# A change to a kernel

A Trainium2 kernel in Tile. Each change is traced through the code before it is run; then its result is given, and at the end why.

## The inputs

From the reference program:

~~~python
D_MODEL = 1024
BATCH = 1
SEQ = 512
DEPTH = 2
MEM_LEN = 256
BLOCK_Q = 128
H_A = 8
DH_A = 64
DC_A = 128
H_IDX = 8
DH_IDX = 64
TOPK_MAX = 256
H_SB = 8
DH_SB = 64
C_CONV = 512
CONV_W = 3
W_A = H_A * DH_A
W_SB = H_SB * DH_SB
W_BRANCH = 512
N_BRANCH = 3
H_X = 4
DH_X = 128
D_FF = 2816
N_BUCKETS = 32
MAX_DISTANCE = 128
DN_ALPHA = (2 * DEPTH) ** 0.25
DN_BETA = (8 * DEPTH) ** -0.25
LN_EPS = 1e-5
N_LN = 4
SPLITS = (W_A, DC_A, H_IDX * DH_IDX, DH_IDX, H_IDX, W_SB, W_SB, W_SB,
          C_CONV, C_CONV, C_CONV, D_MODEL, D_MODEL, D_MODEL)
P_TOTAL = sum(SPLITS)
kernel_name = "hybrid_dsa_stickbreak_shortconv_gated"
_drawn_inputs = setup_inputs
def setup_inputs(seed: int = 0) -> dict:
    key = jax.random.key(seed)
    ks = jax.random.split(key, 20)
    n = jax.random.normal
    f32 = jnp.float32
    return {
        "x": n(ks[0], (BATCH, SEQ, D_MODEL), f32),
        "mem": n(ks[1], (BATCH, MEM_LEN, D_MODEL), f32),
        "ln_g": 1.0 + 0.01 * n(ks[2], (DEPTH, N_LN, D_MODEL), f32),
        "ln_b": 0.01 * n(ks[3], (DEPTH, N_LN, D_MODEL), f32),
        "ffn_w_in": n(ks[4], (DEPTH, 2, D_MODEL, 2 * D_FF), f32) * D_MODEL ** -0.5,
        "ffn_w_out": n(ks[5], (DEPTH, 2, D_FF, D_MODEL), f32) * (D_FF ** -0.5 * DN_BETA),
        "w_mix_in": n(ks[6], (DEPTH, D_MODEL, P_TOTAL), f32) * D_MODEL ** -0.5,
        "b_gate": 0.01 * n(ks[7], (DEPTH, N_BRANCH, D_MODEL), f32),
        "kv_norm_g": 1.0 + 0.01 * n(ks[8], (DEPTH, DC_A), f32),
        "w_uk": n(ks[9], (DEPTH, H_A, DH_A, DC_A), f32) * DH_A ** -0.5,
        "w_uv": n(ks[10], (DEPTH, H_A, DC_A, DH_A), f32) * DC_A ** -0.5,
        "conv_w": n(ks[11], (DEPTH, CONV_W, C_CONV), f32) * CONV_W ** -0.5,
        "w_branch": n(ks[12], (DEPTH, N_BRANCH, W_BRANCH, D_MODEL), f32) * W_BRANCH ** -0.5,
        "w_mix_out": n(ks[13], (DEPTH, D_MODEL, D_MODEL), f32) * (D_MODEL ** -0.5 * DN_BETA),
        "xa_wq": n(ks[14], (DEPTH, D_MODEL, H_X * DH_X), f32) * D_MODEL ** -0.5,
        "xa_wkv": n(ks[15], (DEPTH, D_MODEL, 2 * H_X * DH_X), f32) * D_MODEL ** -0.5,
        "xa_wo": n(ks[16], (DEPTH, H_X * DH_X, D_MODEL), f32) * ((H_X * DH_X) ** -0.5 * DN_BETA),
        "rel_bias": 0.1 * n(ks[17], (N_BUCKETS, H_A), f32),
    }
def setup_inputs(seed=0):
    import zlib
    import numpy as np
    out = dict(_drawn_inputs(seed))
    spreads = {}
    factors = {'b_gate': 8.0, 'kv_norm_g': 8.0, 'rel_bias': 8.0}
    for name, (base, spread) in spreads.items():
        noise = np.random.default_rng([zlib.crc32(name.encode()), seed]).standard_normal(out[name].shape)
        drawn = base * np.exp(spread * noise) if base else spread * noise
        out[name] = __import__('jax').numpy.asarray(drawn.astype(out[name].dtype))
    for name, factor in factors.items():
        out[name] = (out[name] * factor).astype(out[name].dtype)
    return out
~~~

## The kernel

This version passes the check below.

~~~python
import math
from contextlib import ExitStack
import concourse.bass as bass
import concourse.tile as tile
from concourse import mybir
from concourse._compat import with_exitstack
F32 = mybir.dt.float32
F32R = mybir.dt.float32r
AF = mybir.ActivationFunctionType
OP = mybir.AluOpType
AX = mybir.AxisListType
DEPTH, S, D, M = 2, 512, 1024, 256
DFF = 2816
NJ = DFF // 128
NT = S // 128
KD = D // 128
H = 8
HX = 4
EPS = 1e-5
ALPHA = (2 * DEPTH) ** 0.25
IDX_SCALE = (8 ** -0.5) * (64 ** -0.5)
TOPK = 128
FAR = 1e30
LOW = 1e38
TAKEN = -3e38
CUT = -2e38
SKEW = 384
@with_exitstack
def trunk_kernel(ctx: ExitStack, tc: tile.TileContext, x_in, xt_in, mem_in, ln_g, ln_b, ffn_in, ffn_out,
                 mix_in, b_gate, kv_g, w_u, conv_w, branch, mix_out, xa_q, xa_k, xa_v, xa_o,
                 rel_bias, onehot, out):
    nc = tc.nc
    V, A, G, PE = nc.vector, nc.scalar, nc.gpsimd, nc.tensor
    consts = ctx.enter_context(tc.tile_pool(name="consts", bufs=1))
    big = ctx.enter_context(tc.tile_pool(name="big", bufs=1))
    wp = ctx.enter_context(tc.tile_pool(name="wp", bufs=1))
    ar = ctx.enter_context(tc.tile_pool(name="ar", bufs=1))
    small = ctx.enter_context(tc.tile_pool(name="small", bufs=8))
    psum = ctx.enter_context(tc.tile_pool(name="psum", bufs=1, space=bass.MemoryType.PSUM))
    dram = ctx.enter_context(tc.tile_pool(name="dram", bufs=1, space=bass.MemoryType.DRAM))
    NBUF = {"A": 28, "B": 14, "C": 8, "D": 4, "T": 4, "G": 3}
    NBANK = {"Z": 2, "O": 2, "X": 2, "P": 2}
    def sb(tag, dt=F32, shape=(128, 512)):
        return ar.tile(list(shape), dt, name=f"a{tag}", tag=tag, bufs=NBUF[tag])
    def pair(tag, shape=(128, 512)):
        return sb(tag, F32R, shape), sb(tag, F32R, shape)
    def bank(tag, shape=(128, 512)):
        return psum.tile(list(shape), F32, name=f"p{tag}", tag=tag, bufs=NBANK[tag])
    def sm(n=1, tag="s1"):
        return small.tile([128, n], F32, name=tag, tag=tag, bufs=8 if tag in ("mx", "sums", "m8") else 4)
    def f(ap):
        return ap.bitcast(F32)
    def mm3(o, lhs, rhs, start, stop, late_rhs=False):
        lh, ll = lhs
        rh, rl = rhs
        PE.matmul(o, lh, rh, start=start, stop=False)
        if late_rhs:
            PE.matmul(o, ll, rh, start=False, stop=False)
            PE.matmul(o, lh, rl, start=False, stop=stop)
        else:
            PE.matmul(o, lh, rl, start=False, stop=False)
            PE.matmul(o, ll, rh, start=False, stop=stop)
    def split(dst, src):
        h, l = dst
        A.copy(h, src)
        V.tensor_sub(l, src, f(h))
    def cut(hl, *idx):
        return tuple(t[idx] for t in hl)
    def wst(n=1024):
        return wp.tile([128, 1152], F32, name="wst", tag="wst", bufs=3)[:, :n]
    def load_unit(src):
        st = wst()
        nc.sync.dma_start(st, src)
        return st
    def unit_pieces(src, n):
        st = wst()
        hl = [wp.tile([128, 1024], F32R, name=t, tag=t, bufs=4) for t in ("wh", "wl")]
        for i in range(n):
            c = (slice(None), slice(i * 1024 // n, (i + 1) * 1024 // n))
            nc.sync.dma_start(st[c], src[c])
            split(cut(hl, *c), st[c])
            yield hl
    def unit(src, ahead=3000):
        with tc.high_priority(offset=ahead):
            st = load_unit(src)
            h = wp.tile([128, 1024], F32R, name="wh", tag="wh", bufs=4)
            l = wp.tile([128, 1024], F32R, name="wl", tag="wl", bufs=4)
            A.copy(h, st)
            V.tensor_sub(l, st, f(h))
        return h, l
    ident = consts.tile([128, 128], F32, name="ident")
    G.memset(ident, 0.0)
    G.affine_select(out=ident, in_=ident, pattern=[[-1, 128]], compare_op=OP.not_equal, fill=1.0,
                    base=0, channel_multiplier=1)
    lowmask = consts.tile([128, 128], F32, name="lowmask")
    G.memset(lowmask, 0.0)
    G.affine_select(out=lowmask, in_=lowmask, pattern=[[-1, 128]], compare_op=OP.is_ge, fill=LOW,
                    base=0, channel_multiplier=1)
    neghalf = consts.tile([128, 4], F32, name="neghalf")
    G.memset(neghalf, -0.5)
    bg = consts.tile([128, DEPTH, 3, KD], F32, name="bg")
    nc.gpsimd.dma_start(bg, b_gate)
    G.tensor_scalar(bg, bg, 0.5, None, op0=OP.mult)
    cw = consts.tile([128, DEPTH, 3, 4], F32, name="cw")
    nc.gpsimd.dma_start(cw, conv_w)
    kvg = consts.tile([128, DEPTH, 128], F32, name="kvg")
    nc.gpsimd.dma_start(kvg, bass.AP(tensor=kv_g.tensor, offset=kv_g.offset,
                                     ap=[[0, 128], [128, DEPTH], [1, 128]]))
    X = {}
    def load_x():
        for tb in range(NT):
            for hf in range(2):
                X[tb, hf] = sb("A")
                nc.scalar.dma_start(X[tb, hf], x_in[tb * 128:(tb + 1) * 128, hf * 512:(hf + 1) * 512])
    xT = {}
    def new_xT():
        xT["h"] = big.tile([128, KD, S], F32R, name="xTh", tag="xTh")
        xT["l"] = big.tile([128, KD, S], F32R, name="xTl", tag="xTl")
    xr = {}
    def build_xT(tb, tag="X", raw=False):
        for c2 in range(2):
            p = bank(tag, (128, 4, 128))
            for i in range(4):
                PE.transpose(p[:, i, :], X[tb, c2][:, i * 128:(i + 1) * 128], ident)
            s = (slice(None), slice(4 * c2, 4 * c2 + 4), slice(tb * 128, (tb + 1) * 128))
            split((xT["h"][s], xT["l"][s]), p)
            for kp in (2 * c2, 2 * c2 + 1) if raw else ():
                if tb % 2 == 0:
                    xr[tb // 2, kp] = sb("A", shape=(128, 2, 256))
                A.copy(xr[tb // 2, kp][:, :, tb % 2 * 128:tb % 2 * 128 + 128], p[:, kp % 2 * 2:kp % 2 * 2 + 2, :])
    def proj(ps, w, t0=0, n=S):
        for k in range(KD):
            mm3(ps[:, t0:t0 + n], cut(w, slice(None), slice(k * 128, (k + 1) * 128)),
                (xT["h"][:, k, t0:t0 + n], xT["l"][:, k, t0:t0 + n]), k == 0, k == KD - 1)
    def proj_first(blocks):
        for t0 in (0, 256):
            for ps, w in blocks:
                proj(ps, w, t0, 256)
    vdr = dram.tile([H, 128, SKEW], F32, name="vdr")
    vrow = dram.tile([H, SKEW], F32, name="vrow")
    def bias_rows():
        oh = sb("T")[:32, :SKEW]
        nc.gpsimd.dma_start(oh, onehot)
        ohr = sb("T", F32R)[:32, :SKEW]
        V.tensor_copy(ohr, oh)
        rb = sb("T")[:32, :128]
        G.memset(rb, 0.0)
        nc.gpsimd.dma_start(rb[:, :H], rel_bias)
        rbs = cut(pair("G"), slice(0, 32), slice(0, 128))
        split(rbs, rb)
        p = bank("X")
        for i in range(2):
            PE.matmul(p[:, :SKEW], rbs[i], ohr, start=i == 0, stop=i == 1)
        t = sb("T")
        A.copy(t[:H, :SKEW], p[:H, :SKEW])
        far = sm(1, "far")
        V.tensor_copy(far[:H], t[:H, 0:1])
        V.tensor_scalar(t[:H, :SKEW], t[:H, :SKEW], far[:H], -1.0, op0=OP.subtract, op1=OP.mult)
        nc.gpsimd.dma_start(vrow, t[:H, :SKEW])
        nc.gpsimd.dma_start(vdr, vrow[:, None, :].to_broadcast([H, 128, SKEW]))
    def ln_load(l, i):
        gb = []
        for src in (ln_g, ln_b):
            for hf in range(2):
                t = sb("T")
                nc.scalar.dma_start(t, bass.AP(tensor=src.tensor, offset=src.offset + (l * 4 + i) * D + hf * 512,
                                               ap=[[0, 128], [1, 512]]))
                gb.append(t)
        return gb
    def resid(tb, hf, ps, coef, st):
        V.scalar_tensor_tensor(X[tb, hf], ps, coef, X[tb, hf], op0=OP.mult, op1=OP.add)
        V.bn_stats(st[:, hf, :], X[tb, hf])
    def layer_norm(tb, st, gb, final, tag="X", raw=False):
        mv = sm(2, "mv")
        V.bn_aggr(mv, st)
        rs = sm(1, "rs")
        G.tensor_scalar(rs, mv[:, 1:2], EPS / (ALPHA * ALPHA), None, op0=OP.add)
        G.tensor_tensor(rs, rs, neghalf[:, :1], op=OP.pow)
        for hf in range(2):
            c = slice(hf * 512, (hf + 1) * 512)
            V.scalar_tensor_tensor(X[tb, hf], X[tb, hf], mv[:, 0:1], gb[hf], op0=OP.subtract, op1=OP.mult)
            V.scalar_tensor_tensor(X[tb, hf], X[tb, hf], rs, gb[2 + hf], op0=OP.mult, op1=OP.add)
            if final:
                nc.scalar.dma_start(out[tb * 128:(tb + 1) * 128, c], X[tb, hf])
        if not final:
            build_xT(tb, tag, raw)
    def out_blocks(lhs, src, coef, l, i):
        nu = len(lhs) // 2
        gb = ln_load(l, i)
        new_xT()
        ws = [[unit(src(hf, u)) for u in range(nu)] for hf in range(2)]
        for tb in range(NT):
            st = small.tile([128, 2, 6], F32, name="st", tag="st", bufs=6)
            for hf in range(2):
                acc = bank("PZOX"[tb])
                for j in range(2 * nu):
                    mm3(acc, cut(lhs[j], slice(None), slice(tb * 128, (tb + 1) * 128)),
                        cut(ws[hf][j // 2], slice(None), slice(j % 2 * 512, (j % 2 + 1) * 512)),
                        j == 0, j == 2 * nu - 1)
                resid(tb, hf, acc, coef, st)
            layer_norm(tb, st, gb, False, "XPOX"[tb], True)
    def out_product(n, lhs_of, src, coef, l, i, hold, final=False, raw=False):
        lhs = []
        nu = n // 2
        sts = [small.tile([128, 2, 6], F32, name="st", tag="st", bufs=6) for _ in range(NT)]
        def step(acc, tb, u, w):
            for i2 in range(2):
                j = 2 * u + i2
                mm3(acc, cut(lhs[j], slice(None), slice(tb * 128, (tb + 1) * 128)),
                    cut(w, slice(None), slice(i2 * 512, (i2 + 1) * 512)), j == 0, j == n - 1)
        for hf in range(2):
            if hf == 1:
                gb = ln_load(l, i)
            accs = [bank("ZZOO"[tb]) for tb in range(NT)]
            held = []
            for u in range(nu):
                w = unit(src(hf, u))
                if hf == 0:
                    lhs += [lhs_of(2 * u), lhs_of(2 * u + 1)]
                if hf == 1 and u >= nu - hold:
                    held.append((u, w))
                    continue
                for tb in range(NT):
                    step(accs[tb], tb, u, w)
            if hf == 1 and not final:
                new_xT()
            for tb in range(NT):
                for u, w in held:
                    step(accs[tb], tb, u, w)
                resid(tb, hf, accs[tb], coef, sts[tb])
                if hf == 1:
                    layer_norm(tb, sts[tb], gb, final, "PXXX"[tb], raw)
    def token_sums():
        T = [[pair("B" if i < 3 or kp == 0 else "C", (128, 2, 256)) for kp in range(2)] for i in range(4)]
        t = [[sb("A", shape=(128, 2, 256)) for _ in range(2)] for _ in range(4)]
        for i in range(4):
            for kp in range(2):
                x11, x12, x21, x22 = xr[0, kp], xr[1, kp], xr[0, 2 + kp], xr[1, 2 + kp]
                if i == 0:
                    V.tensor_sub(t[0][kp], x11, x12)
                elif i == 1:
                    V.scalar_tensor_tensor(t[1][kp], t[0][kp], -1.0, x22, op0=OP.mult, op1=OP.subtract)
                elif i == 2:
                    V.tensor_sub(t[2][kp], x22, x12)
                else:
                    V.scalar_tensor_tensor(t[3][kp], t[1][kp], -1.0, x21, op0=OP.mult, op1=OP.subtract)
                split(T[i][kp], t[i][kp])
        xr.clear()
        return T
    def weight_sums(src_a, src_b):
        with tc.high_priority(offset=3000):
            lo, hi = (slice(None), slice(0, 512)), (slice(None), slice(512, 1024))
            a = load_unit(src_a)
            b = load_unit(src_b)
            b1 = b[hi]
            wa, s12, s34 = ([wp.tile([128, 1024], F32R, name=t, tag=t, bufs=4) for t in ("wh", "wl")]
                            for _ in range(3))
            split(wa, a)
            s1, s3 = sb("T"), sb("T")
            V.tensor_add(s1, b[lo], b[hi])
            V.tensor_add(s3, a[lo], b[lo])
            s2, s4 = sb("T"), sb("T")
            V.tensor_add(s2, s1, a[lo])
            split(cut(s12, *hi), s2)
            split(cut(s12, *lo), s1)
            split(cut(s34, *lo), s3)
            V.tensor_add(s4, a[hi], s2)
            split(cut(s34, *hi), s4)
            w22 = pair("D")
            split(w22, b1)
        return {"11": cut(wa, *lo), "12": cut(wa, *hi), "22": w22, "s1": cut(s12, *lo), "s2": cut(s12, *hi),
                "s3": cut(s34, *lo), "s4": cut(s34, *hi)}
    def glu(j, pa, pb, gT):
        t = sb("G")
        A.activation(t, pa, AF.Silu)
        gT.append(sb("A" if j < 20 else "C"))
        V.tensor_mul(gT[j], pb, t)
    def ffn(l, k, final=False, pre=None):
        gT = []
        first = []
        for j in range(2):
            for ab in range(2):
                first.append((bank("PZ"[j]), pre.pop(0) if pre else unit(ffn_in[l, k, j, ab])))
        T = token_sums()
        proj_first(first)
        for j in range(2):
            glu(j, first[2 * j][0], first[2 * j + 1][0], gT)
        def plain(j, tag):
            ps = []
            for ab in range(2):
                w = unit(ffn_in[l, k, j, ab])
                ps.append(bank(tag))
                proj(ps[-1], w)
            glu(j, ps[0], ps[1], gT)
        def product(o, w, rhs):
            for kb in range(4):
                mm3(o, cut(w, slice(None), slice(kb * 128, kb * 128 + 128)), rhs(kb),
                    kb == 0, kb == 3)
        def quadrant(kh, th):
            return lambda kb: tuple(xT[c][:, 4 * kh + kb, th * 256:th * 256 + 256] for c in "hl")
        def token_sum(i):
            return lambda kb: cut(T[i][kb // 2], slice(None), kb % 2, slice(None))
        plain(2, "P")
        for j in range(3, NJ - 1):
            w = weight_sums(ffn_in[l, k, j, 0], ffn_in[l, k, j, 1])
            p1, p26, p57, p34 = (bank(t, (128, 2, 256)) for t in "PXZO")
            s, t1, t2, t3 = (sb(t, shape=(128, 2, 256)) for t in "CGCG")
            product(p1[:, 0, :], w["11"], quadrant(0, 0))
            A.copy(s[:, 0, :], p1[:, 0, :])
            product(p26[:, 1, :], w["s2"], token_sum(1))
            product(p26[:, 0, :], w["12"], quadrant(1, 0))
            V.tensor_add(t1, p26, s[:, 0:1, :].to_broadcast([128, 2, 256]))
            A.activation(t1[:, 0, :], t1[:, 0, :], AF.Silu)
            product(p57[:, 0, :], w["s1"], token_sum(0))
            product(p57[:, 1, :], w["s3"], token_sum(2))
            V.tensor_add(t2, p57, t1[:, 1:2, :].to_broadcast([128, 2, 256]))
            V.tensor_add(s[:, 1, :], p57[:, 0, :], t2[:, 1, :])
            product(p34[:, 0, :], w["s4"], quadrant(1, 1))
            product(p34[:, 1, :], w["22"], token_sum(3))
            V.tensor_add(t3, p34, t2)
            A.activation(t3[:, 0, :], t3[:, 0, :], AF.Silu)
            gT.append(sb("A" if j < 20 else "C"))
            V.scalar_tensor_tensor(gT[j][:, :256], t3[:, 1, :], -1.0, t1[:, 0, :], op0=OP.mult, op1=OP.mult)
            V.scalar_tensor_tensor(gT[j][:, 256:], s[:, 1, :], -1.0, t3[:, 0, :], op0=OP.mult, op1=OP.mult)
            if l == 0 and k == 0 and j == 6:
                load_x()
        plain(NJ - 1, "X")
        if l == 0 and k == 0:
            bias_rows()
        def parts(j):
            with tc.high_priority(offset=400):
                hl = pair("B" if j < 7 else "C" if j < 10 else "D" if j < 12 else "A")
                split(hl, gT[j])
            return hl
        out_product(NJ, parts, lambda hf, u: ffn_out[l, k, hf, u], 0.5 / ALPHA, l, 3 * k, 4, final,
                    k == 1 and not final)
    xsp = dram.tile([NT, 2, 128, 512], F32, name="xsp")
    def pack_q(tag, ps, t0=0, scale=None):
        out = []
        for hp in range(2):
            t = sb(tag, F32R)
            r, o = slice(hp * 64, hp * 64 + 64), slice(64 - hp * 64, 128 - hp * 64)
            if scale is None:
                A.copy(t[r, t0:], ps[r, t0:])
                V.tensor_sub(t[o, t0:], ps[r, t0:], f(t[r, t0:]))
            else:
                A.activation(t[r, t0:], ps[r, t0:], AF.Copy, scale=scale)
                V.scalar_tensor_tensor(t[o, t0:], ps[r, t0:], scale, f(t[r, t0:]), op0=OP.mult, op1=OP.subtract)
            out.append(t)
        return out
    def pack_k(pk):
        kd = [sb("B", F32R) for _ in range(2)]
        kl = []
        for hp in range(2):
            r = slice(hp * 64, hp * 64 + 64)
            for o in (hp, 1 - hp):
                A.copy(kd[hp][o * 64:o * 64 + 64, :], pk[r, :])
            kl.append(low_rows("B", pk, kd[hp], hp))
        return kd, kl
    def pack_v(pv):
        vr = sb("G")
        A.copy(vr, pv)
        pt = bank("X", (128, 4, 128))
        for b in range(4):
            PE.transpose(pt[:, b, :], vr[:, b * 128:(b + 1) * 128], ident)
        vt = []
        for hp in range(2):
            t = sb("B", F32R, (128, 4, 128))
            r, o = slice(hp * 64, hp * 64 + 64), slice(64 - hp * 64, 128 - hp * 64)
            A.copy(t[:, :, r], pt[:, :, r])
            V.tensor_sub(t[:, :, o], pt[:, :, r], f(t[:, :, r]))
            vt.append(t)
        return vt
    def head_values(vt, y, hp, P, tag):
        r, o = slice(hp * 64, hp * 64 + 64), slice(64 - hp * 64, 128 - hp * 64)
        po = bank("O")
        pT = transposed(P, 0)
        for kb in range(4):
            cur, pT = pT, transposed(P, kb + 1) if kb < 3 else None
            for i in range(2):
                PE.matmul(po[:, kb * 128:], vt[hp][:, kb, :], cur[i], start=kb == 0 and i == 0,
                          stop=kb == 3 and i == 1)
        t = sb(tag)
        A.copy(t[r, :], po[o, :])
        V.tensor_add(t[r, :], po[r, :], t[r, :])
        split(cut(y, r, slice(None)), t[r, :])
    def low_rows(tag, src, high, hp):
        t = sb(tag, F32R)
        r, o = slice(hp * 64, hp * 64 + 64), slice(64 - hp * 64, 128 - hp * 64)
        G.memset(f(t[o, :]), 0.0)
        V.tensor_sub(t[r, :], src[r, :], f(high[r, :]))
        return t
    def dot64(o, q, kd, kl, c0, W):
        PE.matmul(o, q[:, c0:c0 + 128], kd[:, :W], start=True, stop=False)
        PE.matmul(o, q[:, c0:c0 + 128], kl[:, :W], start=False, stop=True)
    def transposed(P, kb):
        n = (4 - kb) * 128
        pt = bank("X")
        for qb in range(kb, 4):
            PE.transpose(pt[:, (qb - kb) * 128:(qb - kb + 1) * 128], P[qb][:, kb * 128:(kb + 1) * 128], ident)
        pT = pair("D")
        split(cut(pT, slice(None), slice(0, n)), pt[:, :n])
        return cut(pT, slice(None), slice(0, n))
    def mixer(l):
        for tb in range(NT):
            for hf in range(2):
                nc.scalar.dma_start(xsp[tb, hf], X[tb, hf])
                del X[tb, hf]
        def block(i, t0=0):
            w = unit(mix_in[l, i])
            ps = bank("P")
            proj(ps, w, t0, S - t0)
            return ps
        first = [(bank(t), unit(mix_in[l, i])) for t, i in (("P", 0), ("P", 1), ("Z", 6), ("Z", 7))]
        proj_first(first)
        yc, ya, yb, acc = [], [], [], {}
        def conv_in(pcc, pch):
            c = sb("G")
            A.copy(c, pcc)
            z = small.tile([128, S + 4], F32, name="zc", tag="zc", bufs=1)
            G.memset(z[:, :2], 0.0)
            V.tensor_mul(z[:, 2:S + 2], pch, c)
            return z
        def conv(j):
            z = z0 if j == 0 else conv_in(block(6 + 3 * j), block(7 + 3 * j))
            y = sb("G")
            A.activation(y, z[:, 2:S + 2], AF.Copy, scale=cw[:, l, 2, j:j + 1])
            V.scalar_tensor_tensor(y, z[:, 1:S + 1], cw[:, l, 1, j:j + 1], y, op0=OP.mult, op1=OP.add)
            V.scalar_tensor_tensor(y, z[:, 0:S], cw[:, l, 0, j:j + 1], y, op0=OP.mult, op1=OP.add)
            pcb = block(8 + 3 * j)
            V.tensor_mul(y, pcb, y)
            yc.append(pair("A"))
            split(yc[j], y)
        z0 = conv_in(first[2][0], first[3][0])
        raw = sb("T")
        A.copy(raw, first[0][0])
        pt = bank("X", (128, 4, 128))
        for b in range(4):
            PE.transpose(pt[:, b, :], raw[:, b * 128:(b + 1) * 128], ident)
        cn = sb("T", shape=(128, 4, 128))
        ss = sm(4, "ss")
        for b in range(4):
            A.activation(cn[:, b, :], pt[:, b, :], AF.Square, accum_out=ss[:, b:b + 1])
        rk = sm(4, "rk")
        G.tensor_scalar(rk, ss, 1.0 / 128, EPS, op0=OP.mult, op1=OP.add)
        G.tensor_tensor(rk, rk, neghalf, op=OP.pow)
        for b in range(4):
            V.scalar_tensor_tensor(cn[:, b, :], pt[:, b, :], rk[:, b:b + 1], kvg[:, l, :], op0=OP.mult,
                                   op1=OP.mult)
        pt = bank("X")
        for b in range(4):
            PE.transpose(pt[:, b * 128:(b + 1) * 128], cn[:, b, :], ident)
        ckT = pair("A")
        split(ckT, pt)
        pik = first[1][0]
        raw = sb("T")
        A.copy(raw, pik)
        ikd, ikl = pair("D")
        for o in (0, 64):
            s = (slice(o, o + 64), slice(None))
            A.copy(ikd[s], pik[0:64, :])
            V.tensor_sub(ikl[s], pik[0:64, :], f(ikd[s]))
        pt = bank("X", (128, 4, 128))
        for b in range(4):
            PE.transpose(pt[:, b, :], raw[:, b * 128:(b + 1) * 128], ident)
        iw = small.tile([128, 4, 8], F32, name="iw", tag="iw", bufs=2)
        A.activation(iw, pt[:, :, 64:72], AF.Copy, scale=IDX_SCALE)
        scores = wst(1152)
        sc = {1: scores[:, 0:256], 2: scores[:, 256:640], 3: scores[:, 640:1152]}
        for p in range(4):
            iq = pack_q("B", block(2 + p, 128), 128)
            for hp in range(2):
                h = 2 * p + hp
                for qb in (1, 2, 3):
                    W = (qb + 1) * 128
                    z = bank("Z")
                    dot64(z[:, :W], iq[hp], ikd, ikl, qb * 128, W)
                    r = sb("T")
                    A.activation(r[:, :W], z[:, :W], AF.Relu)
                    wcol = iw[:, qb, h:h + 1]
                    if h == 0:
                        V.tensor_scalar(sc[qb][:, :W], r[:, :W], wcol, None, op0=OP.mult)
                    else:
                        V.scalar_tensor_tensor(sc[qb][:, :W], r[:, :W], wcol, sc[qb][:, :W],
                                               op0=OP.mult, op1=OP.add)
        for qb in (1, 2, 3):
            d = slice(qb * 128, (qb + 1) * 128)
            V.tensor_sub(sc[qb][:, d], sc[qb][:, d], lowmask)
        def topk_rounds(r0, r1):
            for r in range(r0, r1):
                for qb in (1, 2, 3):
                    W = (qb + 1) * 128
                    m8 = sm(8, "m8")
                    V.max(m8, sc[qb][:, :W])
                    V.match_replace(out=sc[qb][:, :W], in_to_replace=m8, in_values=sc[qb][:, :W],
                                    imm_value=TAKEN)
                    if r == TOPK // 8 - 1:
                        V.tensor_scalar(sc[qb][:, :W], sc[qb][:, :W], CUT, FAR, op0=OP.is_gt, op1=OP.mult)
        def sb_proj(p):
            q = pack_q("B", block(18 + 3 * p))
            kd, kl = pack_k(block(19 + 3 * p))
            vt = pack_v(block(20 + 3 * p))
            yb.append(pair("A"))
            return q, kd, kl, vt
        def sb_weights(pr, hp):
            q, kd, kl, vt = pr
            P = []
            for qb in range(4):
                W = (qb + 1) * 128
                d = slice(qb * 128, W)
                z = bank("Z")
                dot64(z[:, :W], q[hp], kd[hp], kl[hp], qb * 128, W)
                m = sb("T")
                A.activation(m[:, :W], z[:, :W], AF.Sigmoid, scale=-0.125)
                s = sb("C")
                A.activation(s[:, :W], z[:, :W], AF.Sigmoid, scale=0.125)
                for t, fill in ((m, 1.0), (s, 0.0)):
                    G.affine_select(out=t[:, d], in_=t[:, d], pattern=[[-1, 128]], compare_op=OP.is_gt,
                                    fill=fill, base=0, channel_multiplier=1)
                mr = m[:, :W][:, ::-1]
                V.tensor_tensor_scan(mr, mr, mr, 1.0, op0=OP.mult, op1=OP.bypass)
                ins = V.tensor_mul(s[:, :W - 1], s[:, :W - 1], m[:, 1:W])
                P.append(s)
            return P, ins
        def open_gate(b, j, tag="G"):
            pg = block(34 + 8 * b + j)
            g = sb(tag)
            A.activation(g, pg, AF.Tanh, scale=0.5, bias=bg[:, l, b, j:j + 1])
            return g
        def gate(b, j, ys, w, i, g=None):
            g = g or open_gate(b, j)
            pb = bank("P")
            for k in range(4):
                mm3(pb, cut(w, slice(None), slice(i * 512 + k * 128, i * 512 + (k + 1) * 128)), ys[k],
                    k == 0, k == 3)
            if j in acc:
                V.scalar_tensor_tensor(g, g, 1.0, pb, op0=OP.add, op1=OP.mult)
                V.tensor_add(acc[j], acc[j], g)
            else:
                acc[j] = sb("A")
                V.scalar_tensor_tensor(acc[j], g, 1.0, pb, op0=OP.add, op1=OP.mult)
        def gates(b, jp, ys, early={}):
            w = unit(branch[l, jp, b])
            for i in range(2):
                gate(b, 2 * jp + i, ys, w, i, early.get(2 * jp + i))
        pend = None
        for st in range(8):
            p, hp = divmod(st, 2)
            if hp == 0:
                pr = sb_proj(p)
            P, ins = sb_weights(pr, hp)
            if st < 4:
                conv(st)
            else:
                gates(2, st - 4, yc)
            if pend:
                head_values(*pend)
            pend = (pr[3], yb[p], hp, P, "T")
            with tc.issue_after(ins.ins):
                topk_rounds(2 * st, 2 * st + 2)
        head_values(*pend)
        w_st = load_unit(w_u[l])
        pt = bank("X")
        for p in range(4):
            PE.transpose(pt[:, p * 128:(p + 1) * 128], w_st[:, p * 128:(p + 1) * 128], ident)
        wuk, wuv = pair("B"), pair("A")
        split(wuk, pt)
        split(wuv, w_st[:, 512:])
        def expand(w, p):
            ps = bank("Z")
            mm3(ps, cut(w, slice(None), slice(p * 128, (p + 1) * 128)), ckT, True, True)
            return ps
        def dsa_proj(p):
            q = pack_q("B", block(30 + p), 0, -0.125)
            kd, kl = pack_k(expand(wuk, p))
            return q, kd, kl, pack_v(expand(wuv, p))
        def dsa_weights(pr, p, hp):
            h = 2 * p + hp
            q, kd, kl, vt = pr
            toep = small.tile([128, 256], F32, name="toep", tag="toep", bufs=2)
            nc.scalar.dma_start(toep, bass.AP(tensor=vdr.tensor, offset=vdr.offset + h * 128 * SKEW + 128,
                                              ap=[[SKEW - 1, 128], [1, 256]]))
            P = []
            for qb in range(4):
                W = (qb + 1) * 128
                z = bank("Z")
                dot64(z[:, :W], q[hp], kd[hp], kl[hp], qb * 128, W)
                n0 = max(W - 256, 0)
                V.tensor_add(z[:, n0:W], z[:, n0:W], toep[:, 256 - (W - n0):])
                e = sb("C")
                mx = sm(1, "mx")
                V.tensor_tensor_reduce(out=e[:, :W], in0=z[:, :W], in1=sc[qb][:, :W] if qb else lowmask,
                                       scale=1.0, scalar=3e38, op0=OP.add, op1=OP.min, accum_out=mx)
                sums = sm(1, "sums")
                A.activation(e[:, :W], e[:, :W], AF.Exp, scale=-1.0, bias=mx, accum_out=sums)
                V.reciprocal(sums, sums)
                V.tensor_scalar(e[:, :W], e[:, :W], sums, None, op0=OP.mult)
                P.append(e)
            return P
        pend = None
        for st in range(8):
            p, hp = divmod(st, 2)
            if hp == 0:
                pr = dsa_proj(p)
                ya.append(pair("A"))
            P = dsa_weights(pr, p, hp)
            if hp == 0:
                gw = unit(branch[l, p, 1])
            gate(1, st, yb, gw, hp)
            if pend:
                head_values(*pend)
            pend = (pr[3], ya[p], hp, P, "D")
        early = {j: open_gate(0, j, "T") for j in range(4)}
        mT = memory_load()
        head_values(*pend)
        kT = memory_keys(l, mT)
        mg = []
        for jp in range(4):
            gates(0, jp, ya, early)
            for j in (2 * jp, 2 * jp + 1):
                mg.append(pair("B" if j < 7 else "C"))
                split(mg[j], acc[j])
        for tb in range(NT):
            for hf in range(2):
                X[tb, hf] = sb("A")
                nc.scalar.dma_start(X[tb, hf], xsp[tb, hf])
        out_product(len(mg), mg.__getitem__, lambda hf, u: mix_out[l, hf, u], 0.5 / ALPHA, l, 1, 4)
        return kT, mT
    def memory_load():
        mT = [pair("A", (128, 2, M)) for _ in range(4)]
        for i in range(4):
            t = sb("C", shape=(128, 2, M))
            nc.scalar.dma_start(t, mem_in[i])
            split(mT[i], t)
        return mT
    def memory_keys(l, mT):
        kT = [pair("A", (128, 2, M)) for _ in range(2)]
        for h in range(HX):
            w = unit(xa_k[l, h])
            ps = bank("Z")
            for k in range(KD):
                mm3(ps[:, :M], cut(w, slice(None), slice(k * 128, (k + 1) * 128)),
                    cut(mT[k // 2], slice(None), k % 2, slice(None)), k == 0, k == KD - 1)
            split(cut(kT[h // 2], slice(None), h % 2, slice(None)), ps[:, :M])
        return kT
    def memory_values(l, mT, between):
        vs = [pair("A") for _ in range(2)]
        ps = [bank("P") for _ in range(2)]
        ws = [unit(xa_v[l, u]) for u in range(4)]
        for mb in range(2):
            for k in range(KD):
                mm3(ps[mb], cut(mT[k // 2], slice(None), k % 2, slice(mb * 128, (mb + 1) * 128)),
                    cut(ws[k // 2], slice(None), slice(k % 2 * 512, (k % 2 + 1) * 512)), k == 0, k == KD - 1)
            split(vs[mb], ps[mb])
            between(mb)
        return vs
    def cross(l, kT, mT):
        scale = 128 ** -0.5
        first = [(bank("P" if h < 2 else "Z"), unit(xa_q[l, h])) for h in range(HX)]
        q = [pair("B") for _ in range(HX)]
        oT = []
        def queries(t):
            c = (slice(None), slice(t * 256, t * 256 + 256))
            for h in range(HX):
                proj(*first[h], t * 256, 256)
            for h in range(HX):
                split(cut(q[h], *c), first[h][0][c])
        def weights(t, h):
            e = sb("C", shape=(128, 2, M))
            z = bank("O", (128, 2, M))
            for i in range(2):
                qb = 2 * t + i
                mm3(z[:, i, :], cut(q[h], slice(None), slice(qb * 128, (qb + 1) * 128)),
                    cut(kT[h // 2], slice(None), h % 2, slice(None)), True, True)
            mx = sm(2, "mx")
            V.tensor_reduce(mx, z, axis=AX.X, op=OP.max)
            V.tensor_scalar(mx, mx, -scale, None, op0=OP.mult)
            sums = sm(2, "sums")
            for i in range(2):
                A.activation(e[:, i, :], z[:, i, :], AF.Exp, scale=scale, bias=mx[:, i:i + 1],
                             accum_out=sums[:, i:i + 1])
            V.reciprocal(sums, sums)
            for i in range(2):
                V.tensor_scalar(e[:, i, :], e[:, i, :], sums[:, i:i + 1], None, op0=OP.mult)
            return e
        def turned(e):
            pt = bank("X", (128, 2, 256))
            for mb in range(2):
                for i in range(2):
                    PE.transpose(pt[:, mb, i * 128:(i + 1) * 128], e[:, i, mb * 128:(mb + 1) * 128], ident)
            pT = pair("D", (128, 2, 256))
            split(pT, pt)
            return pT
        def values(t, h, pT):
            o = bank("O")
            for mb in range(2):
                mm3(o[:, :256], cut(vs[mb], slice(None), slice(h * 128, (h + 1) * 128)),
                    cut(pT, slice(None), mb, slice(None)), mb == 0, mb == 1, True)
            split(cut(oT[h], slice(None), slice(t * 256, t * 256 + 256)), o[:, :256])
        queries(0)
        e = {(0, h): weights(0, h) for h in range(HX)}
        queries(1)
        e.update({(1, h): weights(1, h) for h in range(HX)})
        order = [(t, h) for t in range(2) for h in range(HX)]
        pT = {}
        def turn(n):
            if n < len(order):
                pT[n] = turned(e[order[n]])
        vs = memory_values(l, mT, lambda mb: turn(mb))
        oT += [pair("A") for _ in range(HX)]
        for n, (t, h) in enumerate(order):
            values(t, h, pT[n])
            turn(n + 2)
        out_blocks(oT, lambda hf, u: xa_o[l, hf, u], 1.0 / ALPHA, l, 2)
    new_xT()
    with tc.high_priority(offset=8000):
        head = unit_pieces(ffn_in[0, 0, 0, 0], 2)
        for n in range(8):
            if n in (0, 2):
                w0 = next(head)
            t = xr[n // 4, n % 4] = sb("A", shape=(128, 2, 256))
            nc.sync.dma_start(t, xt_in[n // 4, n % 4])
            s = (slice(None), slice(2 * (n % 4), 2 * (n % 4) + 2), slice(n // 4 * 256, n // 4 * 256 + 256))
            split((xT["h"][s], xT["l"][s]), t)
            if n == 3:
                w1 = unit(ffn_in[0, 0, 0, 1], 0)
    pre = [w0, w1]
    for l in range(DEPTH):
        ffn(l, 0, pre=pre)
        cross(l, *mixer(l))
        ffn(l, 1, final=l == DEPTH - 1)
def _layout(inp):
    import numpy as np
    a = {k: np.asarray(v) for k, v in inp.items()}
    L = DEPTH
    c = np.ascontiguousarray
    def cols(w):
        n = w.shape[-1] // 128
        return w.reshape(L, KD, 128, n, 128).transpose(0, 3, 2, 1, 4).reshape(L, n, 128, 1024)
    def rows(w):
        n = w.shape[1] // 256
        return w.reshape(L, n, 2, 128, 2, 512).transpose(0, 4, 1, 3, 2, 5).reshape(L, 2, n, 128, 1024)
    w = a["ffn_w_in"].reshape(L, 2, KD, 128, 2, NJ, 128)
    ffn_in = w.transpose(0, 1, 5, 4, 3, 2, 6).reshape(L, 2, NJ, 2, 128, 1024)
    ffn_out = a["ffn_w_out"].reshape(L, 2, NJ // 2, 2, 128, 2, 512).transpose(0, 1, 5, 2, 4, 3, 6)
    ffn_out = ffn_out.reshape(L, 2, 2, NJ // 2, 128, 1024)
    o = np.cumsum([0, 512, 128, 512, 64, 8, 512, 512, 512, 512, 512, 512, 1024, 1024, 1024])
    qa, ckv, iq, ik, iw, qs, ks, vs, cb, cc, ch, ga, gb, gc = [
        a["w_mix_in"][:, :, o[i]:o[i + 1]] for i in range(14)]
    def b(t, j):
        return t[:, :, j * 128:(j + 1) * 128]
    pad = np.zeros((L, D, 56), np.float32)
    parts = [ckv, ik, iw, pad, iq]
    parts += [b(t, j) for j in range(4) for t in (cc, ch, cb)]
    parts += [b(t, j) for j in range(4) for t in (qs, ks, vs)]
    parts += [qa, ga, gb, gc]
    mix_in = cols(np.concatenate(parts, axis=-1))
    br = a["w_branch"].reshape(L, 3, 4, 128, 4, 2, 128).transpose(0, 4, 1, 3, 5, 2, 6)
    br = br.reshape(L, 4, 3, 128, 1024)
    wuk = a["w_uk"].reshape(L, 4, 128, 128).transpose(0, 2, 1, 3).reshape(L, 128, 512)
    wuv = a["w_uv"].transpose(0, 2, 1, 3).reshape(L, 128, 512)
    xk, xv = a["xa_wkv"][:, :, :512], a["xa_wkv"][:, :, 512:]
    xv = xv.reshape(L, 4, 2, 128, 512).transpose(0, 1, 3, 2, 4).reshape(L, 4, 128, 1024)
    idx = 256 - np.arange(SKEW)
    n = np.maximum(idx, 0)
    nf = np.maximum(n, 1).astype(np.float32)
    large = 16 + (np.log(nf / np.float32(16)) / np.float32(math.log(8.0)) * np.float32(16)).astype(np.int32)
    bucket = np.where(n < 16, n, np.minimum(large, 31))
    onehot = ((np.arange(32)[:, None] == bucket[None, :]) & (idx >= 0)[None, :]).astype(np.float32)
    return {k: c(v) for k, v in {
        "x": a["x"].reshape(S, D), "xt": a["x"].reshape(2, 256, 4, 2, 128).transpose(0, 2, 4, 3, 1),
        "mem": a["mem"].reshape(M, 4, 2, 128).transpose(1, 3, 2, 0), "ln_g": a["ln_g"], "ln_b": a["ln_b"],
        "ffn_in": ffn_in, "ffn_out": ffn_out, "mix_in": mix_in,
        "b_gate": a["b_gate"].reshape(L, 3, KD, 128).transpose(3, 0, 1, 2),
        "kv_g": a["kv_norm_g"], "w_u": np.concatenate([wuk, wuv], axis=-1),
        "conv_w": a["conv_w"].reshape(L, 3, 4, 128).transpose(3, 0, 1, 2),
        "branch": br, "mix_out": rows(a["w_mix_out"]), "xa_q": cols(a["xa_wq"]), "xa_k": cols(xk),
        "xa_v": xv, "xa_o": rows(a["xa_wo"]), "rel_bias": a["rel_bias"], "onehot": onehot}.items()}
def kernel(**inputs):
    import concourse.bacc as _bacc
    import concourse.tile as _tile
    from concourse import mybir as _mybir
    from concourse.bass_utils import run_bass_kernel_spmd as _run
    nc = _bacc.Bacc("TRN2", target_bir_lowering=False, num_devices=1)
    arrays, args = {}, []
    for name, v in _layout(inputs).items():
        arrays[f"in_{name}"] = v
        args.append(nc.dram_tensor(f"in_{name}", v.shape, _mybir.dt.from_np(v.dtype), kind="ExternalInput").ap())
    args.append(nc.dram_tensor("out_x", (S, D), F32, kind="ExternalOutput").ap())
    with _tile.TileContext(nc, schedule_with_timeline_sim=True) as tc:
        trunk_kernel(tc, *args)
    r = _run(nc, [arrays], core_ids=[0])
    return r.results[0]["out_x"].reshape(1, S, D)
~~~

## The check

Each version is built for the chip and then run in the instruction-level simulator with its race detector on. The run must end, and the outputs must be finite and agree with the reference within bounds. A version can fail by a data race, a semaphore race, a deadlock, NaN or inf, wrong values, a read of memory that it has not written, or a refusal by the build. The simulator fills memory that was never written with NaN and refuses most reads of bytes that still belong to an earlier tile. Tile gives a tile its slot at its first write; tiles of one tag take their slots in the order in which the code first writes them, while other ready work may be reordered; a deadlock over slots is found when the kernel is built.

## Change 1, to the kernel above

~~~diff
--- before.py
+++ after.py
@@ -38,7 +38,7 @@
     small = ctx.enter_context(tc.tile_pool(name="small", bufs=8))
     psum = ctx.enter_context(tc.tile_pool(name="psum", bufs=1, space=bass.MemoryType.PSUM))
     dram = ctx.enter_context(tc.tile_pool(name="dram", bufs=1, space=bass.MemoryType.DRAM))
-    NBUF = {"A": 28, "B": 14, "C": 8, "D": 4, "T": 4, "G": 3}
+    NBUF = {"A": 28, "B": 12, "C": 8, "D": 6, "T": 4, "G": 3}
     NBANK = {"Z": 2, "O": 2, "X": 2, "P": 2}
     def sb(tag, dt=F32, shape=(128, 512)):
         return ar.tile(list(shape), dt, name=f"a{tag}", tag=tag, bufs=NBUF[tag])
@@ -231,7 +231,7 @@
                 if hf == 1:
                     layer_norm(tb, sts[tb], gb, final, "PXXX"[tb], raw)
     def token_sums():
-        T = [[pair("B" if i < 3 or kp == 0 else "C", (128, 2, 256)) for kp in range(2)] for i in range(4)]
+        T = [[pair("B" if i < 3 else "CD"[kp], (128, 2, 256)) for kp in range(2)] for i in range(4)]
         t = [[sb("A", shape=(128, 2, 256)) for _ in range(2)] for _ in range(4)]
         for i in range(4):
             for kp in range(2):
@@ -329,7 +329,7 @@
             bias_rows()
         def parts(j):
             with tc.high_priority(offset=400):
-                hl = pair("B" if j < 7 else "C" if j < 10 else "D" if j < 12 else "A")
+                hl = pair("B" if j < 6 else "C" if j < 9 else "D" if j < 12 else "A")
                 split(hl, gT[j])
             return hl
         out_product(NJ, parts, lambda hf, u: ffn_out[l, k, hf, u], 0.5 / ALPHA, l, 3 * k, 4, final,
@@ -371,14 +371,12 @@
             V.tensor_sub(t[:, :, o], pt[:, :, r], f(t[:, :, r]))
             vt.append(t)
         return vt
-    def head_values(vt, y, hp, P, tag):
+    def head_values(vt, y, hp, pT, tag):
         r, o = slice(hp * 64, hp * 64 + 64), slice(64 - hp * 64, 128 - hp * 64)
         po = bank("O")
-        pT = transposed(P, 0)
         for kb in range(4):
-            cur, pT = pT, transposed(P, kb + 1) if kb < 3 else None
             for i in range(2):
-                PE.matmul(po[:, kb * 128:], vt[hp][:, kb, :], cur[i], start=kb == 0 and i == 0,
+                PE.matmul(po[:, kb * 128:], vt[hp][:, kb, :], pT[kb][i], start=kb == 0 and i == 0,
                           stop=kb == 3 and i == 1)
         t = sb(tag)
         A.copy(t[r, :], po[o, :])
@@ -393,14 +391,21 @@
     def dot64(o, q, kd, kl, c0, W):
         PE.matmul(o, q[:, c0:c0 + 128], kd[:, :W], start=True, stop=False)
         PE.matmul(o, q[:, c0:c0 + 128], kl[:, :W], start=False, stop=True)
-    def transposed(P, kb):
-        n = (4 - kb) * 128
-        pt = bank("X")
-        for qb in range(kb, 4):
-            PE.transpose(pt[:, (qb - kb) * 128:(qb - kb + 1) * 128], P[qb][:, kb * 128:(kb + 1) * 128], ident)
-        pT = pair("D")
-        split(cut(pT, slice(None), slice(0, n)), pt[:, :n])
-        return cut(pT, slice(None), slice(0, n))
+    def transposed(P):
+        out = {}
+        for group in ((0,), (1, 3), (2,)):
+            pt = bank("X")
+            n = 0
+            for kb in group:
+                out[kb] = slice(n, n + (4 - kb) * 128)
+                for qb in range(kb, 4):
+                    PE.transpose(pt[:, n:n + 128], P[qb][:, kb * 128:(kb + 1) * 128], ident)
+                    n += 128
+            pT = pair("D")
+            split(cut(pT, slice(None), slice(0, n)), pt[:, :n])
+            for kb in group:
+                out[kb] = cut(pT, slice(None), out[kb])
+        return out
     def mixer(l):
         for tb in range(NT):
             for hf in range(2):
@@ -549,16 +554,16 @@
             if hp == 0:
                 pr = sb_proj(p)
             P, ins = sb_weights(pr, hp)
+            pT = transposed(pend[3]) if pend else None
             if st < 4:
                 conv(st)
             else:
                 gates(2, st - 4, yc)
             if pend:
-                head_values(*pend)
+                head_values(*pend[:3], pT, pend[4])
             pend = (pr[3], yb[p], hp, P, "T")
             with tc.issue_after(ins.ins):
                 topk_rounds(2 * st, 2 * st + 2)
-        head_values(*pend)
         w_st = load_unit(w_u[l])
         pt = bank("X")
         for p in range(4):
@@ -597,22 +602,27 @@
                 V.tensor_scalar(e[:, :W], e[:, :W], sums, None, op0=OP.mult)
                 P.append(e)
             return P
-        pend = None
         for st in range(8):
             p, hp = divmod(st, 2)
+            if st == 0:
+                pT = transposed(pend[3])
             if hp == 0:
                 pr = dsa_proj(p)
                 ya.append(pair("A"))
+            if st == 0:
+                head_values(*pend[:3], pT, pend[4])
             P = dsa_weights(pr, p, hp)
+            pT = transposed(pend[3]) if st else None
             if hp == 0:
                 gw = unit(branch[l, p, 1])
             gate(1, st, yb, gw, hp)
-            if pend:
-                head_values(*pend)
-            pend = (pr[3], ya[p], hp, P, "D")
+            if st:
+                head_values(*pend[:3], pT, pend[4])
+            pend = (pr[3], ya[p], hp, P, "G")
+        pT = transposed(pend[3])
         early = {j: open_gate(0, j, "T") for j in range(4)}
         mT = memory_load()
-        head_values(*pend)
+        head_values(*pend[:3], pT, pend[4])
         kT = memory_keys(l, mT)
         mg = []
         for jp in range(4):
~~~

### Trace

1. Hunks in order.
   - `NBUF`: "B" 14→12, "D" 4→6.
   - `token_sums`: the last pair (i = 3, kp = 1) moves from "C" to "D", and i = 3, kp = 0 moves from "B" to "C".
   - `parts`: B for j<6, C for j<9, D for j<12, then A.
   - `head_values`: takes finished transposes `pT` instead of P.
   - `transposed`: three X banks and three D pairs per call, groups (0), (1,3), (2).
   - Stick-breaking loop: transposes before `conv`/`gates`, values after. The closing `head_values` is removed.
   - DSA loop: that last stick-breaking head moves into trip 0. The scratch tag "D" becomes "G". Final transposes precede `early` and `memory_load`.

2. Space. Before, 28+14+8+4+4+3 = 61 slots; after, 28+12+8+6+4+3 = 61. All are 2 KiB per partition, so the total is unchanged.

3. `token_sums`, tag by tag. i = 0..2 gives 3·2·2 = 12 B tiles, which is exactly 12. i = 3 gives 2 C and 2 D. In the product loop `w22 = pair("D")` takes 2 per trip, so 6−2 leaves two trips in flight. C holds 2 from T, plus `s` and `t2` per trip, plus gT[20] at the end. Eight slots cover these.

4. `parts`. j = 0..5 takes 12 B, free once the products have read T. j = 6..8 takes 6 C beside gT[20] and gT[21], which are C: 8 of 8. j = 9..11 takes 6 D, exactly 6. j = 12..21 takes 20 A beside 8 X tiles. gT[0..11] have already released 12 A slots by j = 12, and each split frees another. At j = 19, 16 are wanted with 19 freed. At j = 21, 20 are wanted with 20 freed. It closes.

5. `transposed` slices. Group (0) fills 0:512. Group (1,3) gives kb = 1 0:384 and kb = 3 384:512. Group (2) gives 0:256. None passes the 512-column bank. `po[:, kb * 128:]` has (4−kb)·128 columns, which matches each slice. `start` is still set only at kb = 0, i = 0, over the whole bank, so the later adds land on set bits, as the Trainium skill's PSUM page describes for `first_mm`. Values are unchanged.

6. D slots in the mixer. Does a call that takes all six D ever meet another D holder? `ikd, ikl` are last read by the p = 3 indexer dots, before the first call at st = 1. DSA scratch is now "G". Each later `transposed` follows the previous `head_values` in the code. `conv`, `gates`, `dsa_proj` and `memory_load` take no D. Six suffice.

7. C slots. At st = 1, `sb_weights` holds 4 new tiles and the old P holds 4, which is 8. `transposed(pend[3])` then frees the old 4. The DSA loop is alike. Trip 0 reads the old P before its own `dsa_weights`. `memory_load` takes C after the last transposes. No excess.

8. B slots in the mixer loops. `sb_proj` takes q 2, kd 2, kl 2, vt 2 = 8, with at most one older vt tile still awaited (`vt[hp]` with hp = 1): 9. DSA trip 0 has wuk 2, 8 new tiles and one old vt, which is 11. At st = 2 the sum is again 11. All are within 12.

9. Moved head and names. `pend = None` is gone, so DSA trip 0 finds the stick-breaking tuple. `head_values(*pend[:3], pT, pend[4])` writes yb[3] rows before `gate(1, st, yb, gw, hp)` reads all four ys. Afterwards `pT` is None at st = 0, but no read follows until st = 1 sets it. Final scratch: `early` holds the 4 T tiles, and the head uses "G" (3 slots), free of T.

10. Other holders of B that the diff does not touch. In `cross`, `q = [pair("B") for _ in range(HX)]` is 8. In the merge:
   `mg.append(pair("B" if j < 7 else "C"))`
   The line stands outside every hunk. j = 0..6 gives seven pairs, so 14 B tiles. The limit was 14 and is now 12. mg[0]..mg[5] fill all twelve slots, and `split(mg[6], acc[6])` must first write the thirteenth.

11. Can a slot come free in time? The mg tiles are read only by `out_product(len(mg), mg.__getitem__, ..., 4)`, with n = 8, nu = 4, hold = 4. At hf = 0, u = 3 reads lhs[6] and lhs[7] to finish every acc. At hf = 1 all four units are held, and the steps read lhs[0] again for tb = 0..3. mg[0] is therefore released only after the tb = 3 step of hf = 1.

12. Could reordering run those hf = 1 reads first? `accs = [bank("ZZOO"[tb]) ...]` uses both Z and both O banks. The hf = 1 accs need banks released by `resid` of hf = 0, and that needs the hf = 0 sums to finish with lhs[6]. The circle is mg[6] → release of an mg tile in 0..5 → hf = 1 matmuls → banks of hf = 0 → mg[6]. No order of ready work breaks it.

13. Other suspects: stale B data is not possible, since the write waits for a slot rather than taking a used one. No operand becomes illegal. `issue_after(ins.ins)` still ties only the top-k rounds to the last scan product.

14. Weighing. The regrouped transposes, the moved head and the re-tagged FFN pairs all hold. The shrunken B tag does not cover the unedited merge, which needs 14 live tiles against 12 slots. The shortage is certain on every schedule and would be found when slots are assigned at build time, before any value is computed. The forecast is a deadlock over slots.

Verdict before the run: it deadlocks (chance of passing: 3 in 100).

### Result

The version deadlocked.

~~~text
DeadlockException: Deadlock detected!
Tile zc_18225 (needed by I-18226, InstMemset from kernel.py::426) is waiting for a slot of tag 'zc' (without tag= or offset=, a tile's tag is its name) of pool 'small' (bufs=1); all of that tag's slots are held by zc_17505.
Tile toep_20388 (needed by I-20389, InstDMACopy from kernel.py::586) is waiting for a slot of tag 'toep' (without tag= or offset=, a tile's tag is its name) of pool 'small' (bufs=2); all of that tag's slots are held by toep_20083, toep_20183.
Tile aT_9581 (needed by I-9582, InstDMACopy from kernel.py::166) is waiting for a slot of tag 'T' of pool 'ar' (bufs=4); all of that tag's slots are held by aT_8733, aT_8735, aT_8737, aT_8739.
Tile aB_8573 (needed by I-8575, InstTensorCopy from kernel.py::65) is waiting for a slot of tag 'B' of pool 'ar' (bufs=12); all of that tag's slots are held by aB_8309, aB_8310, aB_8313, aB_8314, aB_8353, aB_8354, aB_8357, aB_8358, aB_8463, aB_8464, aB_8467, aB_8468.
Tile pZ_8741 (needed by I-8771, InstMatmult from kernel.py::56) is waiting for a slot of tag 'Z' of pool 'psum' (bufs=2); all of that tag's slots are held by pZ_8601, pZ_8602.
Tile pO_8743 (needed by I-8869, InstMatmult from kernel.py::56) is waiting for a slot of tag 'O' of pool 'psum' (bufs=2); all of that tag's slots are held by pO_8603, pO_8604.
Tile wh_8765 (needed by I-8767, InstTensorCopy from kernel.py::88) is waiting for a slot of tag 'wh' (without tag= or offset=, a tile's tag is its name) of pool 'wp' (bufs=4); all of that tag's slots are held by wh_8697, wh_8747, wh_8753, wh_8759.
Tile wst_8982 (needed by I-8983, InstDMACopy from kernel.py::73) is waiting for a slot of tag 'wst' (without tag= or offset=, a tile's tag is its name) of pool 'wp' (bufs=3); all of that tag's slots are held by wst_8763, wst_8968, wst_8975.
If the tiles on a line above must be live at the same time, raise bufs= for their tag or give some of them another tag.
[cut]
~~~

## Trying a fix

Steps 10 to 12 found this fault: aB_8573 is the thirteenth B tile, mg[6]'s first, behind bufs=12; pZ_8741 and pO_8743 wait on hf = 0 banks. The message is cut. The seventh pair needs another tag; C has room, while restoring B to 14 would undo the trade.

~~~diff
--- before.py
+++ after.py
@@ -629,5 +629,5 @@
             gates(0, jp, ya, early)
             for j in (2 * jp, 2 * jp + 1):
-                mg.append(pair("B" if j < 7 else "C"))
+                mg.append(pair("B" if j < 6 else "C"))
                 split(mg[j], acc[j])
         for tb in range(NT):
~~~

Six pairs fill the twelve B slots and two pairs take four of eight C slots. The last P is released by the final transposes and the memory staging tiles by their splits, so C is free in time. The eight `e` tiles of `cross` must wait for mg[6] and mg[7], but nothing in `out_product` needs C back. Slot totals are unchanged. The remaining risk is a fault in the regrouped transposes that the deadlock hid. Chance of passing: 90 in 100.

The patched version passed the check.

The pass shows that the slots now suffice when the kernel is built and that the values agree in the simulator; the patched version was not run on a chip. The patch cures the circle and keeps `"B": 12`. It takes two more C slots during `out_product`, four in all, since mg[7] already held two. The forecast's "The eight `e` tiles of `cross` must wait" is too strong: C has eight slots, so four can be taken beside mg[6] and mg[7]. By the count, tag "D", with six slots, was another place for mg[6]; that was not run. No hunk was tested alone.

## Why change 1 failed

A tile waits until its tag has a free slot, and lowering the tag's count binds every allocation of that tag, lines outside the hunks included. Before the change the merge was protected by `"B": 14`, an exact fit for the seven pairs of `j < 7`. The reads that free a slot depended on the seventh pair before the change too, but with fourteen slots that pair did not have to wait for them.

On a chip. The build stops while the instructions are being ordered, so no program exists and nothing reaches a chip.

The trace in hindsight. Steps 10 to 12 decided it, and the run bears them out. Recounted: 61 slots before and after, 12 B tiles in `token_sums`, 20 A tiles against 20 freed at j = 21, and 11 B tiles in DSA trip 0.

The patched version differs from the failing one only in the merge line and passed. So the slot counts of steps 3, 4, 6, 7, 8 and 9 suffice together: the re-tagged FFN pairs, six D slots, C in the loops and the moved head. No second fault showed.

To carry over. When a tag's `bufs` is lowered, list every allocation of that tag, unedited lines included, and compare the tiles live together with the new count. Where they exceed it, check whether the reads that would free a slot depend on the tile that is waiting.
